# A change to a kernel

A Trainium2 kernel in Tile. Each change is traced through the code before it is run; then its result is given, and at the end why.

## The inputs

From the reference program:

~~~python
D_MODEL = 2048
BATCH = 1
SEQ = 256
DEPTH = 1
POOL_WIDTH = 1024
POOL_GROUPS = 4
POOL_WINDOWS = (2, 4, 8, 16)
POOL_GROUP_DIM = POOL_WIDTH // POOL_GROUPS
CONF_WIDTH = 1024
CONF_KERNEL = 31
SCONV_WIDTH = 1024
SCONV_KERNEL = 3
N_BRANCH = 3
OFF_POOL = POOL_WIDTH
OFF_CONF = OFF_POOL + 2 * CONF_WIDTH
OFF_SCONV = OFF_CONF + 3 * SCONV_WIDTH
D_IN = OFF_SCONV + N_BRANCH * D_MODEL
D_FF = 5504
FFN_KERNEL = 3
EPS = 1e-6
kernel_name = 'hybrid_pool_conformer_shortconv_block'
_drawn_inputs = setup_inputs
def setup_inputs(seed: int = 0) -> dict:
    key = jax.random.key(seed)
    ks = jax.random.split(key, 24)
    L, D = DEPTH, D_MODEL
    nrm = lambda k, shape, fan: jax.random.normal(k, shape, jnp.float32) * (fan ** -0.5)
    gain = lambda k, shape: 1.0 + 0.05 * jax.random.normal(k, shape, jnp.float32)
    small = lambda k, shape: 0.02 * jax.random.normal(k, shape, jnp.float32)
    return {
        'x': jax.random.normal(ks[0], (BATCH, SEQ, D), jnp.float32),
        'norm1_g': gain(ks[1], (L, D)),
        'w_in': nrm(ks[2], (L, D, D_IN), D),
        'gate_b': small(ks[3], (L, N_BRANCH * D)),
        'pool_w': nrm(ks[4], (L, POOL_GROUPS, POOL_GROUP_DIM, POOL_GROUP_DIM), POOL_GROUP_DIM),
        'pool_scale': gain(ks[5], (L, POOL_WIDTH)),
        'pool_proj': nrm(ks[6], (L, POOL_WIDTH, D), POOL_WIDTH),
        'conf_conv_w': nrm(ks[7], (L, CONF_KERNEL, CONF_WIDTH), CONF_KERNEL),
        'conf_conv_b': small(ks[8], (L, CONF_WIDTH)),
        'conf_ln_g': gain(ks[9], (L, CONF_WIDTH)),
        'conf_ln_b': small(ks[10], (L, CONF_WIDTH)),
        'conf_proj': nrm(ks[11], (L, CONF_WIDTH, D), CONF_WIDTH),
        'sconv_w': nrm(ks[12], (L, SCONV_KERNEL, SCONV_WIDTH), SCONV_KERNEL),
        'sconv_proj': nrm(ks[13], (L, SCONV_WIDTH, D), SCONV_WIDTH),
        'w_o': nrm(ks[14], (L, D, D), D),
        'norm2_g': gain(ks[15], (L, D)),
        'ffn_up': nrm(ks[16], (L, D, 2 * D_FF), D),
        'ffn_conv_w': nrm(ks[17], (L, FFN_KERNEL, 2 * D_FF), FFN_KERNEL),
        'ffn_down': nrm(ks[18], (L, D_FF, D), D_FF),
        'final_g': gain(ks[19], (D,)),
    }
def setup_inputs(seed=0):
    import zlib
    import numpy as np
    out = dict(_drawn_inputs(seed))
    spreads = {}
    factors = {'gate_b': 8.0,
     'pool_scale': 2.673,
     'conf_conv_b': 4.905,
     'conf_ln_g': 3.379,
     'conf_ln_b': 8.0,
     'norm2_g': 2.854}
    for name, (base, spread) in spreads.items():
        noise = np.random.default_rng([zlib.crc32(name.encode()), seed]).standard_normal(out[name].shape)
        drawn = base * np.exp(spread * noise) if base else spread * noise
        out[name] = __import__('jax').numpy.asarray(drawn.astype(out[name].dtype))
    for name, factor in factors.items():
        out[name] = (out[name] * factor).astype(out[name].dtype)
    return out
~~~

## The kernel

This version passes the check below.

~~~python
from collections import deque
from contextlib import ExitStack
import numpy as np
import concourse.bass as bass
import concourse.tile as tile
from concourse import mybir
from concourse.masks import make_identity
from concourse._compat import with_exitstack
F32 = mybir.dt.float32
F32R = mybir.dt.float32r
AF = mybir.ActivationFunctionType
ALU = mybir.AluOpType
PSUM = bass.MemoryType.PSUM
P = 128
S = 256
D = 2048
KD = D // P
W = 1024
KW = W // P
FF = 5504
KF = FF // P
EPS = 1e-6
CK = 31
POOL_WINDOWS = (2, 4, 8, 16)
_SIZES = (
    ("g1", KD), ("gate_b", 3 * KD), ("pool_scale", KW), ("conf_w", KW * CK), ("conf_b", KW),
    ("ln_g", KW), ("ln_b", KW), ("sconv_w", KW * 3), ("g2", KD), ("ffn_w", 2 * KF * 3),
)
VOFF, NV = {}, 0
for _n, _s in _SIZES:
    VOFF[_n] = NV
    NV += _s
@with_exitstack
def hybrid_block(ctx: ExitStack, tc, xT, x, vec, w_in, pool_w, pool_p, conf_p, sconv_p, w_o, up, down, fg, out):
    nc = tc.nc
    const = ctx.enter_context(tc.tile_pool(name="const", bufs=1))
    wp = ctx.enter_context(tc.tile_pool(name="wp", bufs=3))
    hp = ctx.enter_context(tc.tile_pool(name="hp", bufs=1))
    psg = ctx.enter_context(tc.tile_pool(name="psg", bufs=3, space=PSUM))
    psm = ctx.enter_context(tc.tile_pool(name="psm", bufs=2, space=PSUM))
    def load_raw(src):
        raw = wp.tile([P, 1024], F32, name="raw", bufs=5)
        n = 1
        for d in src.shape[1:]:
            n *= d
        v = raw[:, 0:n]
        if len(src.shape) == 3:
            v = v.rearrange("p (a b) -> p a b", a=src.shape[1])
        nc.sync.dma_start(v, src)
        return v, n
    def load_w(src, dst=None):
        raw, n = load_raw(src)
        kt = src.shape[1]
        if dst is None:
            wh = wp.tile([P, 1024], F32R, name="wh")
            wl = wp.tile([P, 1024], F32R, name="wl")
            dst = [w[:, 0:n].rearrange("p (a b) -> p a b", a=kt) for w in (wh, wl)]
        nc.scalar.copy(dst[0], raw)
        nc.vector.tensor_sub(dst[1], raw, dst[0].bitcast(F32))
        return dst
    posts = deque()
    background = deque()
    def run_posts():
        while posts:
            posts.popleft()()
    def tick(n=1):
        for _ in range(min(n, len(background))):
            background.popleft()()
    def gemm_t(src, act, nk, kt=4, ticks=0, at=1, before=None):
        ps = psg.tile([P, 2, 512], F32, name="g")
        for i, k0 in enumerate(range(0, nk, kt)):
            n = min(kt, nk - k0)
            if before is not None:
                before(k0, n)
            wh, wl = load_w(src[:, k0:k0 + n, :])
            for kk in range(n):
                for j in range(2):
                    nc.tensor.matmul(ps[:, j, :], lhsT=wh[:, kk, j * P:(j + 1) * P], rhs=act[:, k0 + kk, :],
                                     start=(k0 + kk == 0), stop=False)
            for kk in range(n):
                for j in range(2):
                    nc.tensor.matmul(ps[:, j, 0:S], lhsT=wl[:, kk, j * P:(j + 1) * P], rhs=act[:, k0 + kk, 0:S],
                                     start=False, stop=(k0 + kk == nk - 1))
            if i == at or k0 + n == nk:
                run_posts()
            tick(ticks)
        return ps
    def first_weights(src, n=2):
        return [load_w(src[:, 2 * i:2 * i + 2, :]) for i in range(n)]
    def gemm_n(src, act, nk, kt=2, ahead=(), last=None, finish=None):
        ps = psg.tile([P, 2, 512], F32, name="g")
        def products(ts, k0, wh, wl):
            n = wh.shape[1]
            for kk in range(n):
                k = k0 + kk
                for t in ts:
                    nc.tensor.matmul(ps[:, t, :], lhsT=act[:, k, t * P:(t + 1) * P], rhs=wh[:, kk, :],
                                     start=(k == 0), stop=False)
                    nc.tensor.matmul(ps[:, t, :], lhsT=act[:, k, S + t * P:S + (t + 1) * P], rhs=wh[:, kk, :],
                                     start=False, stop=False)
            for kk in range(n):
                k = k0 + kk
                for t in ts:
                    nc.tensor.matmul(ps[:, t, :], lhsT=act[:, k, t * P:(t + 1) * P], rhs=wl[:, kk, :],
                                     start=False, stop=(k == nk - 1))
        nb = nk - (8 if last is not None else 0)
        for i, k0 in enumerate(range(0, nb, kt)):
            n = min(kt, nb - k0)
            products((0, 1), k0, *(ahead[i] if i < len(ahead) else load_w(src[:, k0:k0 + n, :])))
            if i == 1:
                run_posts()
        if last is not None:
            chunks = [(k0, load_w(src[:, k0:k0 + 2, :], [last[:, o + k0 - nb:o + k0 - nb + 2, :] for o in (0, 8)]))
                      for k0 in range(nb, nk, 2)]
            for t in range(2):
                for k0, w in chunks:
                    products((t,), k0, *w)
                finish(t, ps)
        return ps
    def fold(ps, pool, out=None, scale=None, bufs=2):
        b = pool.tile([P, 2, S], F32, name="fold_b", bufs=2)
        nc.scalar.copy(b, ps[:, :, S:2 * S])
        if out is None:
            out = pool.tile([P, 2, S], F32, name="fold_o", bufs=bufs)
        nc.vector.tensor_add(out, ps[:, :, 0:S], b)
        if scale is not None:
            nc.vector.tensor_mul(out, out, scale.unsqueeze(1).broadcast_to([P, 2, S]))
        return out
    def split(dst, src):
        nc.scalar.copy(dst[:, :, 0:S], src)
        nc.vector.tensor_sub(dst[:, :, S:2 * S], src, dst[:, :, 0:S].bitcast(F32))
    def rstd_of(ss, width, name):
        r = const.tile([P, 2], F32, name=name)
        nc.vector.tensor_scalar(r, ss, 1.0 / width, EPS, op0=ALU.mult, op1=ALU.add)
        nc.gpsimd.tensor_tensor(r, r, neg_half, op=ALU.pow)
        return r
    def spread(col, dst):
        ps = psm.tile([P, 512], F32, name="m")
        bc = const.tile([P, 2, P], F32, name="bc")
        for t in range(2):
            nc.vector.tensor_scalar_mul(bc[:, t, :], ones, col[:, t:t + 1])
        for t in range(2):
            nc.tensor.matmul(ps[:, t * P:(t + 1) * P], lhsT=bc[:, t, :], rhs=ident, start=True, stop=True)
        nc.scalar.copy(dst, ps[:, 0:S])
    hT = hp.tile([P, KD, 2 * S], F32R, name="hT")
    g1 = const.tile([P, KD], F32, name="g1")
    nc.scalar.dma_start(g1, vec[:, 0:KD])
    vecs = const.tile([P, NV], F32, name="vecs")
    def V(name, i, n=1):
        o = VOFF[name] + i
        return vecs[:, o:o + n]
    ident = const.tile([P, P], F32, name="ident")
    make_identity(nc, ident)
    ones = const.tile([P, P], F32, name="ones")
    nc.gpsimd.memset(ones, 1.0)
    neg_half = const.tile([P, 2], F32, name="neg_half")
    nc.gpsimd.memset(neg_half, -0.5)
    rcount = const.tile([P, 2, 16], F32, name="rcount")
    for i in range(16):
        nc.gpsimd.memset(rcount[:, :, i:i + 1], float(np.float32(1.0) / np.float32(i + 1)))
    rstd2 = const.tile([P, S], F32, name="rstd2")
    mix = ctx.enter_context(ExitStack())
    brp = mix.enter_context(tc.tile_pool(name="brp", bufs=1))
    bA = brp.tile([P, KW, 2 * S], F32R, name="bA")
    bB = brp.tile([P, KW, 2 * S], F32R, name="bB")
    bC = brp.tile([P, KW, 2 * S], F32R, name="bC")
    mp = mix.enter_context(tc.tile_pool(name="mp", bufs=1))
    VP = S + CK - 1
    NCW = KW * (VP + S)
    cw = mp.tile([P, KD * 2 * S], F32, name="confwork", tag="M")
    vpad = cw[:, 0:KW * VP].rearrange("p (c s) -> p c s", c=KW)
    acc = cw[:, KW * VP:NCW].rearrange("p (c s) -> p c s", c=KW)
    lnp = mix.enter_context(tc.tile_pool(name="lnp", bufs=1))
    zstack = mix.enter_context(ExitStack())
    zp = zstack.enter_context(tc.tile_pool(name="zp", bufs=2))
    held = {}
    rstd1 = lnp.tile([P, S], F32, name="rstd1")
    rstd1sq = lnp.tile([P, S], F32, name="rstd1sq")
    ss1 = const.tile([P, 2], F32, name="ss1")
    def load_h(k0, n):
        raw, _ = load_raw(xT[:, k0:k0 + n, :])
        for kk in range(n):
            k = k0 + kk
            nc.scalar.activation(hT[:, k, 0:S], raw[:, kk, :], AF.Copy, scale=g1[:, k:k + 1])
            nc.vector.scalar_tensor_tensor(hT[:, k, S:2 * S], raw[:, kk, :], g1[:, k:k + 1], hT[:, k, 0:S].bitcast(F32),
                                           op0=ALU.mult, op1=ALU.subtract)
    def load_x0():
        held["x0"] = x0 = zp.tile([P, 2, D], F32, name="x0", tag="L", bufs=1)
        nc.sync.dma_start(vecs, vec)
        for t in range(2):
            nc.sync.dma_start(x0[:, t, :], x[t * P:(t + 1) * P, :])
    def row_sums(t):
        nc.scalar.activation(bB[:, 0:4, :], held["x0"][:, t, :].rearrange("p (a b) -> p a b", a=4), AF.Square,
                             accum_out=ss1[:, t:t + 1])
    def first_rstd():
        spread(rstd_of(ss1, D, "r1"), rstd1)
        nc.vector.tensor_mul(rstd1sq, rstd1, rstd1)
    def conv_tap(c, j):
        def go():
            src = vpad[:, c, j:j + S]
            w = V("conf_w", c * CK + j)
            if j == 0:
                nc.scalar.activation(acc[:, c, :], src, AF.Identity, bias=V("conf_b", c), scale=w)
            else:
                nc.vector.scalar_tensor_tensor(acc[:, c, :], src, w, acc[:, c, :], op0=ALU.mult, op1=ALU.add)
        return go
    def token_sums(src, dst):
        ps = psm.tile([P, 512], F32, name="m")
        for t in range(2):
            for c in range(KW):
                nc.tensor.matmul(ps[:, t:t + 1], lhsT=src[:, c, t * P:(t + 1) * P], rhs=ones[:, 0:1],
                                 start=(c == 0), stop=(c == KW - 1))
        nc.scalar.copy(dst, ps[:, 0:2])
    ln_sum = const.tile([P, 2], F32, name="ln_sum")
    ln_sq = const.tile([P, 2], F32, name="ln_sq")
    ln_mean = const.tile([P, 2], F32, name="ln_mean")
    ln_row = lnp.tile([P, S], F32, name="ln_row")
    ln_rrow = lnp.tile([P, S], F32, name="ln_rrow")
    def ln_1():
        token_sums(acc, ln_sum)
        nc.vector.tensor_scalar_mul(ln_mean, ln_sum, 1.0 / W)
        spread(ln_mean, ln_row)
    def ln_2(h):
        def go():
            a = acc[:, 4 * h:4 * h + 4, :]
            nc.vector.tensor_sub(a, a, ln_row.unsqueeze(1).broadcast_to([P, 4, S]))
            nc.scalar.activation(vpad[:, 4 * h:4 * h + 4, 0:S], a, AF.Square)
        return go
    def ln_3():
        token_sums(vpad, ln_sq)
        spread(rstd_of(ln_sq, W, "ln_r"), ln_rrow)
    def ln_4(h):
        def go():
            a = acc[:, 4 * h:4 * h + 4, :]
            nc.vector.tensor_mul(a, a, ln_rrow.unsqueeze(1).broadcast_to([P, 4, S]))
        return go
    def ln_5(i):
        def go():
            a = acc[:, 2 * i:2 * i + 2, :]
            sg = lnp.tile([P, 2, S], F32, name="lsig")
            for j in range(2):
                c = 2 * i + j
                nc.scalar.activation(sg[:, j, :], acc[:, c, :], AF.Sigmoid, bias=V("ln_b", c), scale=V("ln_g", c))
                nc.vector.tensor_scalar(acc[:, c, :], acc[:, c, :], V("ln_g", c), V("ln_b", c),
                                        op0=ALU.mult, op1=ALU.add)
            nc.vector.tensor_mul(a, a, sg)
            split(bB[:, 2 * i:2 * i + 2, :], a)
        return go
    OFF_CONF, OFF_SCONV = 4, 12
    def z_group(g, fn, **kw):
        ps = gemm_t(w_in[g], hT, KD, **kw)
        posts.append(lambda: fn(ps))
    def conf_val(ps):
        held["val"] = fold(ps, zp, scale=rstd1)
    def conf_gate(i):
        def go(ps):
            gte = fold(ps, zp, scale=rstd1)
            nc.scalar.activation(gte, gte, AF.Sigmoid)
            nc.vector.tensor_mul(vpad[:, 2 * i:2 * i + 2, CK - 1:VP], held["val"], gte)
            for j in range(CK):
                background.append(conv_tap(2 * i, j))
                background.append(conv_tap(2 * i + 1, j))
        return go
    nc.gpsimd.memset(vpad[:, :, 0:CK - 1], 0.0)
    for i in range(4):
        if i == 0:
            background.extend([lambda: None, load_x0, lambda: None, lambda: None, lambda: None, lambda: None,
                               lambda: row_sums(0), lambda: row_sums(1), first_rstd])
            z_group(OFF_CONF, conf_val, kt=2, ticks=1, before=load_h)
        else:
            z_group(OFF_CONF + i, conf_val, ticks=1)
        z_group(OFF_CONF + 4 + i, conf_gate(i), ticks=1)
    pl = zp.tile([P, KW, 2 * S], F32R, name="pl", tag="L", bufs=1)
    UP = S + 16
    def pool_group(i, win):
        def go(ps):
            u = zp.tile([P, 2, UP], F32, name="u", bufs=1)
            nc.gpsimd.memset(u[:, :, 0:16], 0.0)
            fold(ps, zp, out=u[:, :, 16:UP], scale=rstd1)
            cur, sh = u, 1
            while sh < win:
                nxt = zp.tile([P, 2, UP], F32, name="us", bufs=2)
                nc.vector.tensor_add(nxt[:, :, 2 * sh - 1:UP], cur[:, :, 2 * sh - 1:UP], cur[:, :, sh - 1:UP - sh])
                cur, sh = nxt, 2 * sh
            pooled = zp.tile([P, 2, S], F32, name="fold_o")
            ud = u[:, :, 16:UP]
            nc.vector.scalar_tensor_tensor(pooled, cur[:, :, 16:UP], 1.0 / win, ud, op0=ALU.mult, op1=ALU.subtract)
            n = win - 1
            nc.vector.tensor_mul(pooled[:, :, 0:n], cur[:, :, 16:16 + n], rcount[:, :, 0:n])
            nc.vector.tensor_sub(pooled[:, :, 0:n], pooled[:, :, 0:n], ud[:, :, 0:n])
            split(pl[:, 2 * i:2 * i + 2, :], pooled)
        return go
    for i, win in enumerate(POOL_WINDOWS):
        z_group(i, pool_group(i, win), ticks=1)
    def sconv_c(ps):
        held["c"] = fold(ps, zp)
    def sconv_h(ps):
        pp = zp.tile([P, 2, UP], F32, name="pp", tag="u", bufs=1)[:, :, 0:S + 2]
        hsv = fold(ps, zp)
        nc.gpsimd.memset(pp[:, :, 0:2], 0.0)
        nc.vector.tensor_mul(hsv, hsv, held["c"])
        nc.vector.tensor_mul(pp[:, :, 2:S + 2], hsv, rstd1sq.unsqueeze(1).broadcast_to([P, 2, S]))
        held["pp"] = pp
    def sconv_b(i):
        def go(ps):
            pp = held["pp"]
            bgv = fold(ps, zp, scale=rstd1)
            cv = zp.tile([P, 2, UP], F32, name="cv", tag="us")[:, :, 0:S]
            for j in range(2):
                c = 3 * (2 * i + j)
                nc.scalar.activation(cv[:, j, :], pp[:, j, 0:S], AF.Copy, scale=V("sconv_w", c))
                for q in (1, 2):
                    nc.vector.scalar_tensor_tensor(cv[:, j, :], pp[:, j, q:q + S], V("sconv_w", c + q),
                                                   cv[:, j, :], op0=ALU.mult, op1=ALU.add)
            nc.vector.tensor_mul(cv, cv, bgv)
            split(bC[:, 2 * i:2 * i + 2, :], cv)
        return go
    def pool_mix(g, ps):
        def go():
            b = zp.tile([P, 2, S], F32, name="fold_b")
            for j in range(2):
                sc = V("pool_scale", 2 * g + j)
                nc.scalar.activation(b[:, j, :], ps[:, j, S:2 * S], AF.Copy, scale=sc)
                nc.vector.scalar_tensor_tensor(b[:, j, :], ps[:, j, 0:S], sc, b[:, j, :], op0=ALU.mult, op1=ALU.add)
            split(bA[:, 2 * g:2 * g + 2, :], b)
        return go
    for i in range(4):
        z_group(OFF_SCONV + 4 + i, sconv_c, ticks=1)
        z_group(OFF_SCONV + 8 + i, sconv_h, ticks=1)
        z_group(OFF_SCONV + i, sconv_b(i), ticks=1)
        posts.append(pool_mix(i, gemm_t(pool_w[i], pl[:, 2 * i:2 * i + 2, :], 2)))
    background.append(ln_1)
    background.extend([ln_2(0), ln_2(1), ln_3, ln_4(0), ln_4(1)])
    background.extend(ln_5(i) for i in range(4))
    total = zp.tile([P, KD, S], F32, name="total", tag="L", bufs=1)
    def gate(b, n, ps):
        def go():
            sg = fold(ps, zp, scale=rstd1)
            for j in range(2):
                nc.scalar.activation(sg[:, j, :], sg[:, j, :], AF.Sigmoid, bias=V("gate_b", KD * b + 2 * n + j))
            held["sg"] = sg
        return go
    def add_branch(b, n, ps):
        def go():
            tot = total[:, 2 * n:2 * n + 2, :]
            sg = held["sg"]
            if b == 0:
                fold(ps, zp, out=tot)
                nc.vector.tensor_mul(tot, tot, sg)
            else:
                br = fold(ps, zp)
                nc.vector.tensor_mul(br, br, sg)
                nc.vector.tensor_add(tot, tot, br)
            if b == 1:
                split(held["merged"][:, 2 * n:2 * n + 2, :], tot)
        return go
    def branch(b, n, proj, act, ticks=0):
        posts.append(gate(b, n, gemm_t(w_in[24 + 8 * b + n], hT, KD, ticks=ticks)))
        posts.append(add_branch(b, n, gemm_t(proj[n], act, KW, ticks=ticks)))
    for n in range(8):
        branch(0, n, pool_p, bA, 2)
        branch(2, n, sconv_p, bC, 2)
    tick(len(background))
    held["merged"] = merged = mp.tile([P, KD, 2 * S], F32R, name="merged", tag="M")
    for n in range(8):
        branch(1, n, conf_p, bB)
    ahead = first_weights(w_o[0])
    run_posts()
    zstack.close()
    xp = ctx.enter_context(tc.tile_pool(name="x1", bufs=1, side="right"))
    x1 = xp.tile([P, 2, D], F32, name="x1")
    nc.sync.dma_start(x1, x.rearrange("(t p) d -> p t d", p=P))
    scratch = xp.tile([P, 512], F32, name="scratch")
    ss2 = const.tile([P, 2, 4], F32, name="ss2")
    sst = const.tile([P, 2], F32, name="sst")
    def residual(ps, xs, ss):
        nc.vector.tensor_add(xs, ps, xs)
        nc.scalar.activation(scratch, xs, AF.Square, accum_out=ss)
    h2 = hp.tile([P, KD, 2 * S], F32R, name="hT")
    def norm_chunk(n, ps):
        def go():
            for t in range(2):
                residual(ps[:, t, :], x1[:, t, 512 * n:512 * n + 512], ss2[:, t, n:n + 1])
            for q in range(2):
                pt = psm.tile([P, 512], F32, name="m")
                for r in range(2):
                    k = 4 * n + 2 * q + r
                    for t in range(2):
                        nc.tensor.transpose(pt[:, r * S + t * P:r * S + (t + 1) * P], x1[:, t, k * P:(k + 1) * P], ident)
                for r in range(2):
                    k = 4 * n + 2 * q + r
                    v = pt[:, r * S:(r + 1) * S]
                    nc.scalar.activation(h2[:, k, 0:S], v, AF.Copy, scale=V("g2", k))
                    nc.vector.scalar_tensor_tensor(h2[:, k, S:2 * S], v, V("g2", k), h2[:, k, 0:S].bitcast(F32),
                                                   op0=ALU.mult, op1=ALU.subtract)
        return go
    def second_rstd():
        nc.vector.reduce_sum(sst, ss2, axis=mybir.AxisListType.X)
        spread(rstd_of(sst, D, "r2"), rstd2)
    for n in range(4):
        posts.append(norm_chunk(n, gemm_n(w_o[n], merged, KD, ahead=ahead)))
        ahead = ()
    mix.close()
    fpool = ctx.enter_context(tc.tile_pool(name="fp", bufs=1))
    fa = fpool.tile([P, KF, 2 * S], F32R, name="fa")
    background.extend([lambda: None, lambda: None, second_rstd])
    with tc.tile_pool(name="up", bufs=2) as upp:
        def up_group(j, ps):
            def go():
                sp = upp.tile([P, 2, S + 2], F32, name="sp")
                nc.gpsimd.memset(sp[:, :, 0:2], 0.0)
                fold(ps, upp, out=sp[:, :, 2:S + 2], scale=rstd2)
                cv = upp.tile([P, 2, S], F32, name="cv")
                for h in range(2):
                    c = 3 * (h * KF + j)
                    nc.scalar.activation(cv[:, h, :], sp[:, h, 0:S], AF.Copy, scale=V("ffn_w", c))
                    for q in (1, 2):
                        nc.vector.scalar_tensor_tensor(cv[:, h, :], sp[:, h, q:q + S], V("ffn_w", c + q), cv[:, h, :],
                                                       op0=ALU.mult, op1=ALU.add)
                nc.scalar.activation(cv[:, 0, :], cv[:, 0, :], AF.Silu)
                nc.vector.tensor_mul(cv[:, 0, :], cv[:, 0, :], cv[:, 1, :])
                split(fa[:, j:j + 1, :], cv[:, 0:1, :])
            return go
        for j in range(KF):
            posts.append(up_group(j, gemm_t(up[j], h2, KD, at=0 if j == 0 else 1, ticks=1)))
        ahead = first_weights(down[0])
        run_posts()
    ss3 = const.tile([P, 2, 4], F32, name="ss3")
    part = const.tile([P, 2], F32, name="part")
    fin = ctx.enter_context(tc.tile_pool(name="fin", bufs=1))
    fgb = fin.tile([P, D], F32, name="fgb")
    nc.sync.dma_start(fgb, fg.broadcast_to([P, D]))
    ov = out.rearrange("(t p) d -> p t d", p=P)
    def take(n, ps):
        def go():
            for t in range(2):
                residual(ps[:, t, :], x1[:, t, 512 * n:512 * n + 512], ss3[:, t, n:n + 1])
            xs = x1[:, :, 512 * n:512 * n + 512]
            nc.vector.tensor_mul(xs, xs, fgb[:, 512 * n:512 * n + 512].unsqueeze(1).broadcast_to([P, 2, 512]))
            if n == 2:
                nc.vector.reduce_sum(part, ss3[:, :, 0:3], axis=mybir.AxisListType.X)
                nc.vector.tensor_scalar(part, part, 1.0 / D, EPS, op0=ALU.mult, op1=ALU.add)
        return go
    def finish(t, ps):
        r = const.tile([P, 1], F32, name=f"r3{t}")
        residual(ps[:, t, :], x1[:, t, 1536:D], ss3[:, t, 3:4])
        nc.vector.tensor_scalar(r, ss3[:, t, 3:4], 1.0 / D, part[:, t:t + 1], op0=ALU.mult, op1=ALU.add)
        nc.gpsimd.tensor_tensor(r, r, neg_half[:, 0:1], op=ALU.pow)
        nc.scalar.activation(x1[:, t, 0:768], x1[:, t, 0:768], AF.Copy, scale=r)
        nc.scalar.dma_start(ov[:, t, 0:768], x1[:, t, 0:768])
        nc.vector.tensor_scalar_mul(x1[:, t, 768:1536], x1[:, t, 768:1536], r)
        nc.sync.dma_start(ov[:, t, 768:1536], x1[:, t, 768:1536])
        nc.vector.scalar_tensor_tensor(x1[:, t, 1536:D], x1[:, t, 1536:D], r, fgb[:, 1536:D], op0=ALU.mult, op1=ALU.mult)
        nc.sync.dma_start(ov[:, t, 1536:D], x1[:, t, 1536:D])
    for n in range(3):
        posts.append(take(n, gemm_n(down[n], fa, KF, ahead=ahead)))
        ahead = ()
    room = hp.tile([P, 16, 512], F32R, name="hT")
    gemm_n(down[3], fa, KF, last=room, finish=finish)
def _tiles(w, width):
    k, n = w.shape
    return np.ascontiguousarray(w.reshape(k // P, P, n // width, width).transpose(2, 1, 0, 3))
def _cols(v):
    v = v.reshape(-1, v.shape[-1])
    r, c = v.shape
    return v.reshape(r, c // P, P).transpose(2, 1, 0).reshape(P, -1)
def kernel(**inputs):
    import concourse.bacc as _bacc
    import concourse.tile as _tile
    from concourse.bass_utils import run_bass_kernel_spmd as _run
    a = {k: np.asarray(v) for k, v in inputs.items()}
    x = np.ascontiguousarray(a["x"][0])
    up = a["ffn_up"][0].reshape(D, 2, KF, P).transpose(0, 2, 1, 3).reshape(D, 2 * FF)
    arrays = {
        "xT": np.ascontiguousarray(x.T.reshape(KD, P, S).transpose(1, 0, 2)),
        "x": x,
        "vec": np.ascontiguousarray(np.concatenate([_cols(v) for v in (
            a["norm1_g"][0], a["gate_b"][0], a["pool_scale"][0], a["conf_conv_w"][0], a["conf_conv_b"][0],
            a["conf_ln_g"][0], a["conf_ln_b"][0], a["sconv_w"][0], a["norm2_g"][0], a["ffn_conv_w"][0])], axis=1)),
        "w_in": _tiles(a["w_in"][0], 256),
        "pool_w": np.ascontiguousarray(a["pool_w"][0].reshape(4, 2, P, 256).transpose(0, 2, 1, 3)),
        "pool_p": _tiles(a["pool_proj"][0], 256),
        "conf_p": _tiles(a["conf_proj"][0], 256),
        "sconv_p": _tiles(a["sconv_proj"][0], 256),
        "w_o": _tiles(a["w_o"][0], 512),
        "up": _tiles(up, 256),
        "down": _tiles(a["ffn_down"][0], 512),
        "fg": np.ascontiguousarray(a["final_g"].reshape(1, D)),
    }
    nc = _bacc.Bacc("TRN2", target_bir_lowering=False, num_devices=1)
    args = [nc.dram_tensor(f"in_{k}", v.shape, mybir.dt.from_np(v.dtype), kind="ExternalInput").ap() for k, v in arrays.items()]
    args.append(nc.dram_tensor("out_0", (S, D), F32, kind="ExternalOutput").ap())
    with _tile.TileContext(nc) as tc:
        hybrid_block(tc, *args)
    r = _run(nc, [{f"in_{k}": v for k, v in arrays.items()}], core_ids=[0])
    return r.results[0]["out_0"].reshape(1, S, D)
~~~

## The check

Each version is built for the chip and then run in the instruction-level simulator with its race detector on. The run must end, and the outputs must be finite and agree with the reference within bounds. A version can fail by a data race, a semaphore race, a deadlock, NaN or inf, wrong values, a read of memory that it has not written, or a refusal by the build. The simulator fills memory that was never written with NaN and refuses most reads of bytes that still belong to an earlier tile. Tile gives a tile its slot at its first write; tiles of one tag take their slots in the order in which the code first writes them, while other ready work may be reordered; a deadlock over slots is found when the kernel is built.

## Change 1, to the kernel above

~~~diff
--- before.py
+++ after.py
@@ -1,3 +1,4 @@
+import math
 from collections import deque
 from contextlib import ExitStack
 import numpy as np
@@ -38,15 +39,14 @@
     hp = ctx.enter_context(tc.tile_pool(name="hp", bufs=1))
     psg = ctx.enter_context(tc.tile_pool(name="psg", bufs=3, space=PSUM))
     psm = ctx.enter_context(tc.tile_pool(name="psm", bufs=2, space=PSUM))
+    held = {}
     def load_raw(src):
         raw = wp.tile([P, 1024], F32, name="raw", bufs=5)
-        n = 1
-        for d in src.shape[1:]:
-            n *= d
+        n = math.prod(src.shape[1:])
         v = raw[:, 0:n]
         if len(src.shape) == 3:
             v = v.rearrange("p (a b) -> p a b", a=src.shape[1])
-        nc.sync.dma_start(v, src)
+        held["load"] = nc.sync.dma_start(v, src).ins
         return v, n
     def load_w(src, dst=None):
         raw, n = load_raw(src)
@@ -56,20 +56,26 @@
             wl = wp.tile([P, 1024], F32R, name="wl")
             dst = [w[:, 0:n].rearrange("p (a b) -> p a b", a=kt) for w in (wh, wl)]
         nc.scalar.copy(dst[0], raw)
-        nc.vector.tensor_sub(dst[1], raw, dst[0].bitcast(F32))
+        held["split"] = nc.vector.tensor_sub(dst[1], raw, dst[0].bitcast(F32)).ins
         return dst
     posts = deque()
     background = deque()
+    due = [0]
     def run_posts():
         while posts:
             posts.popleft()()
-    def tick(n=1):
-        for _ in range(min(n, len(background))):
-            background.popleft()()
-    def gemm_t(src, act, nk, kt=4, ticks=0, at=1, before=None):
+    def pause(n):
+        return [lambda: None] * n
+    def tick(n):
+        due[0] += n
+        while due[0] >= 1 and background:
+            due[0] -= 1
+            with tc.issue_after(held["split"]):
+                background.popleft()()
+    def gemm_t(src, act, nk, ticks=0, at=1, cuts=None, before=None):
         ps = psg.tile([P, 2, 512], F32, name="g")
-        for i, k0 in enumerate(range(0, nk, kt)):
-            n = min(kt, nk - k0)
+        cuts = cuts or [(k0, min(4, nk - k0)) for k0 in range(0, nk, 4)]
+        for i, (k0, n) in enumerate(cuts):
             if before is not None:
                 before(k0, n)
             wh, wl = load_w(src[:, k0:k0 + n, :])
@@ -81,27 +87,31 @@
                 for j in range(2):
                     nc.tensor.matmul(ps[:, j, 0:S], lhsT=wl[:, kk, j * P:(j + 1) * P], rhs=act[:, k0 + kk, 0:S],
                                      start=False, stop=(k0 + kk == nk - 1))
-            if i == at or k0 + n == nk:
+            tick(ticks)
+            if at is not None and i == min(at, len(cuts) - 1):
                 run_posts()
-            tick(ticks)
         return ps
     def first_weights(src, n=2):
         return [load_w(src[:, 2 * i:2 * i + 2, :]) for i in range(n)]
     def gemm_n(src, act, nk, kt=2, ahead=(), last=None, finish=None):
-        ps = psg.tile([P, 2, 512], F32, name="g")
+        if last is None:
+            ps = psg.tile([P, 2, 512], F32, name="g")
+            out = [ps[:, t, :] for t in range(2)]
+        else:
+            out = [psm.tile([P, 512], F32, name="m") for t in range(2)]
         def products(ts, k0, wh, wl):
             n = wh.shape[1]
             for kk in range(n):
                 k = k0 + kk
                 for t in ts:
-                    nc.tensor.matmul(ps[:, t, :], lhsT=act[:, k, t * P:(t + 1) * P], rhs=wh[:, kk, :],
+                    nc.tensor.matmul(out[t], lhsT=act[:, k, t * P:(t + 1) * P], rhs=wh[:, kk, :],
                                      start=(k == 0), stop=False)
-                    nc.tensor.matmul(ps[:, t, :], lhsT=act[:, k, S + t * P:S + (t + 1) * P], rhs=wh[:, kk, :],
+                    nc.tensor.matmul(out[t], lhsT=act[:, k, S + t * P:S + (t + 1) * P], rhs=wh[:, kk, :],
                                      start=False, stop=False)
             for kk in range(n):
                 k = k0 + kk
                 for t in ts:
-                    nc.tensor.matmul(ps[:, t, :], lhsT=act[:, k, t * P:(t + 1) * P], rhs=wl[:, kk, :],
+                    nc.tensor.matmul(out[t], lhsT=act[:, k, t * P:(t + 1) * P], rhs=wl[:, kk, :],
                                      start=False, stop=(k == nk - 1))
         nb = nk - (8 if last is not None else 0)
         for i, k0 in enumerate(range(0, nb, kt)):
@@ -115,8 +125,8 @@
             for t in range(2):
                 for k0, w in chunks:
                     products((t,), k0, *w)
-                finish(t, ps)
-        return ps
+                finish(t, out[t])
+        return out
     def fold(ps, pool, out=None, scale=None, bufs=2):
         b = pool.tile([P, 2, S], F32, name="fold_b", bufs=2)
         nc.scalar.copy(b, ps[:, :, S:2 * S])
@@ -153,6 +163,8 @@
     make_identity(nc, ident)
     ones = const.tile([P, P], F32, name="ones")
     nc.gpsimd.memset(ones, 1.0)
+    warm = const.tile([P, 1], F32, name="warm")
+    nc.scalar.activation(warm, ones[:, 0:1], AF.Sigmoid)
     neg_half = const.tile([P, 2], F32, name="neg_half")
     nc.gpsimd.memset(neg_half, -0.5)
     rcount = const.tile([P, 2, 16], F32, name="rcount")
@@ -173,10 +185,10 @@
     lnp = mix.enter_context(tc.tile_pool(name="lnp", bufs=1))
     zstack = mix.enter_context(ExitStack())
     zp = zstack.enter_context(tc.tile_pool(name="zp", bufs=2))
-    held = {}
     rstd1 = lnp.tile([P, S], F32, name="rstd1")
     rstd1sq = lnp.tile([P, S], F32, name="rstd1sq")
-    ss1 = const.tile([P, 2], F32, name="ss1")
+    ss1 = const.tile([P, 2, 2], F32, name="ss1")
+    sst1 = const.tile([P, 2], F32, name="sst1")
     def load_h(k0, n):
         raw, _ = load_raw(xT[:, k0:k0 + n, :])
         for kk in range(n):
@@ -184,16 +196,18 @@
             nc.scalar.activation(hT[:, k, 0:S], raw[:, kk, :], AF.Copy, scale=g1[:, k:k + 1])
             nc.vector.scalar_tensor_tensor(hT[:, k, S:2 * S], raw[:, kk, :], g1[:, k:k + 1], hT[:, k, 0:S].bitcast(F32),
                                            op0=ALU.mult, op1=ALU.subtract)
-    def load_x0():
-        held["x0"] = x0 = zp.tile([P, 2, D], F32, name="x0", tag="L", bufs=1)
-        nc.sync.dma_start(vecs, vec)
-        for t in range(2):
-            nc.sync.dma_start(x0[:, t, :], x[t * P:(t + 1) * P, :])
-    def row_sums(t):
-        nc.scalar.activation(bB[:, 0:4, :], held["x0"][:, t, :].rearrange("p (a b) -> p a b", a=4), AF.Square,
-                             accum_out=ss1[:, t:t + 1])
+    def row_sums(i):
+        t, h = divmod(i, 2)
+        raw, _ = load_raw(x[t * P:(t + 1) * P, 1024 * h:1024 * (h + 1)])
+        nc.scalar.activation(bB[:, 0:2, :], raw.rearrange("p (a b) -> p a b", a=2), AF.Square, accum_out=ss1[:, t, h:h + 1])
+    def load_vecs():
+        with tc.issue_after(held["load"]):
+            nc.sync.dma_start(vecs, vec)
+    def mean_squares():
+        nc.vector.reduce_sum(sst1, ss1, axis=mybir.AxisListType.X)
+        held["r1"] = rstd_of(sst1, D, "r1")
     def first_rstd():
-        spread(rstd_of(ss1, D, "r1"), rstd1)
+        spread(held["r1"], rstd1)
         nc.vector.tensor_mul(rstd1sq, rstd1, rstd1)
     def conv_tap(c, j):
         def go():
@@ -204,22 +218,18 @@
             else:
                 nc.vector.scalar_tensor_tensor(acc[:, c, :], src, w, acc[:, c, :], op0=ALU.mult, op1=ALU.add)
         return go
-    def token_sums(src, dst):
-        ps = psm.tile([P, 512], F32, name="m")
-        for t in range(2):
-            for c in range(KW):
-                nc.tensor.matmul(ps[:, t:t + 1], lhsT=src[:, c, t * P:(t + 1) * P], rhs=ones[:, 0:1],
-                                 start=(c == 0), stop=(c == KW - 1))
-        nc.scalar.copy(dst, ps[:, 0:2])
-    ln_sum = const.tile([P, 2], F32, name="ln_sum")
-    ln_sq = const.tile([P, 2], F32, name="ln_sq")
-    ln_mean = const.tile([P, 2], F32, name="ln_mean")
     ln_row = lnp.tile([P, S], F32, name="ln_row")
     ln_rrow = lnp.tile([P, S], F32, name="ln_rrow")
+    def channel_sum(src):
+        for h in (4, 2, 1):
+            nc.gpsimd.tensor_add(vpad[:, 0:h, 0:S], src[:, 0:h, :], src[:, h:2 * h, :])
+            src = vpad[:, :, 0:S]
+    def token_row(dst):
+        ps = psm.tile([P, 512], F32, name="m")
+        nc.tensor.matmul(ps[:, 0:S], lhsT=ones, rhs=vpad[:, 0, 0:S], start=True, stop=True)
+        nc.scalar.activation(dst, ps[:, 0:S], AF.Copy, scale=1.0 / W)
     def ln_1():
-        token_sums(acc, ln_sum)
-        nc.vector.tensor_scalar_mul(ln_mean, ln_sum, 1.0 / W)
-        spread(ln_mean, ln_row)
+        channel_sum(acc)
     def ln_2(h):
         def go():
             a = acc[:, 4 * h:4 * h + 4, :]
@@ -227,8 +237,14 @@
             nc.scalar.activation(vpad[:, 4 * h:4 * h + 4, 0:S], a, AF.Square)
         return go
     def ln_3():
-        token_sums(vpad, ln_sq)
-        spread(rstd_of(ln_sq, W, "ln_r"), ln_rrow)
+        channel_sum(vpad[:, :, 0:S])
+    def ln_mean_squares():
+        ps = psm.tile([P, 512], F32, name="m")
+        for t in range(2):
+            nc.tensor.matmul(ps[:, t:t + 1], lhsT=vpad[:, 0, t * P:(t + 1) * P], rhs=ones[:, 0:1], start=True, stop=True)
+        held["ln_r"] = rstd_of(ps[:, 0:2], W, "ln_r")
+    def ln_rstd():
+        spread(held["ln_r"], ln_rrow)
     def ln_4(h):
         def go():
             a = acc[:, 4 * h:4 * h + 4, :]
@@ -262,14 +278,15 @@
                 background.append(conv_tap(2 * i + 1, j))
         return go
     nc.gpsimd.memset(vpad[:, :, 0:CK - 1], 0.0)
-    for i in range(4):
-        if i == 0:
-            background.extend([lambda: None, load_x0, lambda: None, lambda: None, lambda: None, lambda: None,
-                               lambda: row_sums(0), lambda: row_sums(1), first_rstd])
-            z_group(OFF_CONF, conf_val, kt=2, ticks=1, before=load_h)
-        else:
-            z_group(OFF_CONF + i, conf_val, ticks=1)
-        z_group(OFF_CONF + 4 + i, conf_gate(i), ticks=1)
+    z_group(OFF_CONF, conf_val, before=load_h, cuts=[(0, 1), (1, 1), *((k, 2) for k in range(2, KD, 2))])
+    background.extend([*pause(1), lambda: row_sums(0), lambda: row_sums(1), lambda: row_sums(2)])
+    z_group(OFF_CONF + 4, conf_gate(0), ticks=1, at=None)
+    background.extend([lambda: row_sums(3), load_vecs, mean_squares, first_rstd])
+    z_group(OFF_CONF + 1, conf_val, ticks=1, at=3)
+    z_group(OFF_CONF + 5, conf_gate(1), ticks=1.5)
+    for i in (2, 3):
+        z_group(OFF_CONF + i, conf_val, ticks=1.5)
+        z_group(OFF_CONF + 4 + i, conf_gate(i), ticks=1.5)
     pl = zp.tile([P, KW, 2 * S], F32R, name="pl", tag="L", bufs=1)
     UP = S + 16
     def pool_group(i, win):
@@ -291,7 +308,7 @@
             split(pl[:, 2 * i:2 * i + 2, :], pooled)
         return go
     for i, win in enumerate(POOL_WINDOWS):
-        z_group(i, pool_group(i, win), ticks=1)
+        z_group(i, pool_group(i, win))
     def sconv_c(ps):
         held["c"] = fold(ps, zp)
     def sconv_h(ps):
@@ -325,13 +342,14 @@
             split(bA[:, 2 * g:2 * g + 2, :], b)
         return go
     for i in range(4):
-        z_group(OFF_SCONV + 4 + i, sconv_c, ticks=1)
-        z_group(OFF_SCONV + 8 + i, sconv_h, ticks=1)
-        z_group(OFF_SCONV + i, sconv_b(i), ticks=1)
-        posts.append(pool_mix(i, gemm_t(pool_w[i], pl[:, 2 * i:2 * i + 2, :], 2)))
-    background.append(ln_1)
-    background.extend([ln_2(0), ln_2(1), ln_3, ln_4(0), ln_4(1)])
-    background.extend(ln_5(i) for i in range(4))
+        z_group(OFF_SCONV + 4 + i, sconv_c, ticks=1.5)
+        z_group(OFF_SCONV + 8 + i, sconv_h, ticks=1.5)
+        z_group(OFF_SCONV + i, sconv_b(i), ticks=1.5)
+        posts.append(pool_mix(i, gemm_t(pool_w[i], pl[:, 2 * i:2 * i + 2, :], 2, at=None)))
+    background.extend([ln_1, *pause(6), lambda: token_row(ln_row), *pause(1), ln_2(0), *pause(1), ln_2(1), *pause(1),
+                       ln_3, *pause(6), ln_mean_squares, *pause(1), ln_rstd, *pause(1), ln_4(0), *pause(1), ln_4(1)])
+    for i in range(4):
+        background.extend([*pause(1), ln_5(i)])
     total = zp.tile([P, KD, S], F32, name="total", tag="L", bufs=1)
     def gate(b, n, ps):
         def go():
@@ -380,7 +398,7 @@
     def norm_chunk(n, ps):
         def go():
             for t in range(2):
-                residual(ps[:, t, :], x1[:, t, 512 * n:512 * n + 512], ss2[:, t, n:n + 1])
+                residual(ps[t], x1[:, t, 512 * n:512 * n + 512], ss2[:, t, n:n + 1])
             for q in range(2):
                 pt = psm.tile([P, 512], F32, name="m")
                 for r in range(2):
@@ -394,16 +412,18 @@
                     nc.vector.scalar_tensor_tensor(h2[:, k, S:2 * S], v, V("g2", k), h2[:, k, 0:S].bitcast(F32),
                                                    op0=ALU.mult, op1=ALU.subtract)
         return go
+    def second_mean_squares():
+        nc.vector.reduce_sum(sst, ss2, axis=mybir.AxisListType.X)
+        held["r2"] = rstd_of(sst, D, "r2")
     def second_rstd():
-        nc.vector.reduce_sum(sst, ss2, axis=mybir.AxisListType.X)
-        spread(rstd_of(sst, D, "r2"), rstd2)
+        spread(held["r2"], rstd2)
     for n in range(4):
         posts.append(norm_chunk(n, gemm_n(w_o[n], merged, KD, ahead=ahead)))
         ahead = ()
     mix.close()
     fpool = ctx.enter_context(tc.tile_pool(name="fp", bufs=1))
     fa = fpool.tile([P, KF, 2 * S], F32R, name="fa")
-    background.extend([lambda: None, lambda: None, second_rstd])
+    background.extend([*pause(1), second_mean_squares, second_rstd])
     with tc.tile_pool(name="up", bufs=2) as upp:
         def up_group(j, ps):
             def go():
@@ -434,7 +454,7 @@
     def take(n, ps):
         def go():
             for t in range(2):
-                residual(ps[:, t, :], x1[:, t, 512 * n:512 * n + 512], ss3[:, t, n:n + 1])
+                residual(ps[t], x1[:, t, 512 * n:512 * n + 512], ss3[:, t, n:n + 1])
             xs = x1[:, :, 512 * n:512 * n + 512]
             nc.vector.tensor_mul(xs, xs, fgb[:, 512 * n:512 * n + 512].unsqueeze(1).broadcast_to([P, 2, 512]))
             if n == 2:
@@ -443,7 +463,7 @@
         return go
     def finish(t, ps):
         r = const.tile([P, 1], F32, name=f"r3{t}")
-        residual(ps[:, t, :], x1[:, t, 1536:D], ss3[:, t, 3:4])
+        residual(ps, x1[:, t, 1536:D], ss3[:, t, 3:4])
         nc.vector.tensor_scalar(r, ss3[:, t, 3:4], 1.0 / D, part[:, t:t + 1], op0=ALU.mult, op1=ALU.add)
         nc.gpsimd.tensor_tensor(r, r, neg_half[:, 0:1], op=ALU.pow)
         nc.scalar.activation(x1[:, t, 0:768], x1[:, t, 0:768], AF.Copy, scale=r)
~~~

### Trace

**Step 1. Hunks in order.**
- `import math`; `held` moves up; `load_raw` stores `held["load"]`, and `load_w` stores `held["split"]`.
- `due`, `pause` and a new `tick` that carries a balance and wraps each item in `tc.issue_after`.
- `gemm_t`: `cuts` replaces `kt`. `tick` now comes before `run_posts`, posts run at one trip only, and `at=None` skips them.
- `gemm_n`: the last product uses two `psm` tiles "m" instead of one `psg` tile, and returns a list.
- `warm`: a Sigmoid on `ones`.
- `ss1` becomes [P,2,2]; `sst1` is new; `row_sums` runs in quarters through `raw`; `load_vecs`, `mean_squares` and `first_rstd` are separate.
- Layer norm: `channel_sum` on GpSimd in `vpad`, plus `token_row`, `ln_mean_squares` and `ln_rstd`.
- The conformer, pool and sconv loops get new tick rates, and the `ln` queue gets pauses.
- `second_rstd` is split in two, with `pause(1)` in front. `residual` takes `ps[t]`.

**Step 2. Names and operands.** Is `held["split"]` set before the first popped item? The first item pops in the second group, after `load_w` has run, so it is. `row_sums(i)` passes a 2-D source [128,1024]; `math.prod((1024,))` is 1024, which fits `raw`. The Square output is `bB[:, 0:2, :]`, 1024 elements, and matches. `bB` gets its real contents later, from `split` in `ln_5`. `warm` reads `ones` after its memset.

**Step 3. Opening groups.** Group 0 has cuts (0,1),(1,1),(2,2)...(14,2), which cover 16, with no posts and `due`=0. The queue is then pause, rs0, rs1, rs2, and group 4 has 4 ticks, leaving it empty with `due`=0. `at=None` keeps `conf_val(ps0)` and `conf_gate(ps1)` waiting. Next come rs3, load_vecs, mean_squares and first_rstd. Group CONF+1 allocates the third `psg` slot. Its trips 0..3 pop all four items, and at i=3 the tick precedes `run_posts`, so `rstd1` is written before `fold(..., scale=rstd1)`. All four parts of `ss1` are written before `reduce_sum(sst1, ss1)`. `vecs` is loaded before the first tap. This part closes.

**Step 4. PSUM slots with `at=None` at the pool mix.** The waiting tiles are those of `sconv_b` and `pool_mix`, and the next `sconv_c` product takes the third slot. Its trip 1 runs both posts, which frees two slots. There is no cycle. `pool_mix(3)` runs at trip 1 of the first gate product, before `pool_p` reads `bA`. `held["c"]` and `held["pp"]` keep their order, because the deque is first in, first out.

**Step 5. Layer norm.** `channel_sum` writes `vpad[:, 0:h, 0:S]` with h=4,2,1. The output equals the first input exactly and never overlaps the second. SBUF operands are legal for GpSimd. The taps are queued ahead of `ln_1`, so the reads of `vpad` come first. `token_row` multiplies an all-ones [128,128] by channel sums, so every partition gets the token total; the factor 1/W gives the mean. `ln_mean_squares` puts two complete single-matmul groups in separate columns of one bank. The Trainium skill's PSUM page says `first_mm` clears bits, not data, so column 0 survives the second start. `rstd_of` reads it on VectorE, with one PSUM input.

**Step 6. Does the balance in `due` stay at zero?** `tick` does `due[0] += n` and subtracts only while `background` is non-empty; nothing resets it. A surplus persists.
- Taps: 4 × 2 × 31 = 248.
- CONF+5, +2, +6, +3, +7: 5 groups × 4 trips × 1.5 = 30 pops.
- Pool groups: `ticks=0`, so none.
- Sconv: 12 groups × 6 = 72; the `pool_w` products use 0.
- Remaining: 248 − 102 = 146, `due`=0. The queue was never empty after trip 3 of CONF+1, so every tick was spent.
- `ln` items up to `ln_3`, exclusive: 1+6+1+1+1+1+1+1 = 13. From `ln_3` to `ln_4(1)`: 1+6+1+1+1+1+1+1+1 = 14. The `ln_5` part: 8. Sum 35.
- Queue: 146 + 35 = 181.

**Step 7. Branch loop.** `branch(..., 2)` gives 4 trips × 2 = 8 for `w_in` (KD=16) and 2 trips × 2 = 4 for the projection (KW=8), 12 in all. Two branches for each of eight n give 16 × 12 = 192 credits against 181 items. The first branch pops 12 and a middle one 12. The last, starting after 15 × 12 = 180, finds one item left: it pops at the first tick, and the other 11 credits stay. `tick(len(background))` adds 0. `due[0]` = 11. `bB` is complete before `conf_p`, which closes that side.

**Step 8. Who meets the 11 credits?** `branch(1, n, ...)` calls `tick(0)` with an empty queue, so nothing changes. `gemm_n` does not tick. Then `background.extend([*pause(1), second_mean_squares, second_rstd])`. In `gemm_t(up[0], h2, KD, at=0, ticks=1)`, trip i=0 runs `tick(ticks)`: `due` becomes 12 and the loop pops all three items at once. Only afterwards does `run_posts()` run.

**Step 9. What is still in `posts`?** `gemm_n(w_o[3])` ran `norm_chunk(2)` at its i==1, and `norm_chunk(3)` was appended after it returned. No `run_posts` stands between that and up trip 0. Thus `nc.vector.reduce_sum(sst, ss2, ...)` is traced before `residual(..., ss2[:, t, 3:4])` of chunk 3. `ss2` is a fresh `const` tile [P,2,4] with no memset, and only columns 0..2 have a writer. Dependencies follow trace order, so the later write becomes a write after this read and cannot supply it. With one item per trip, the pause would have taken trip 0 and the sum trip 1, after the post; the surplus defeats that spacing.

**Step 10. Remaining places.** In the last `gemm_n`, two "m" tiles fill both `psm` slots; no later `psm` user exists, and each bank has its own `start=(k == 0)`. `finish(t, out[t])` passes the [P,512] tile to `residual(ps, ...)`, so the shapes agree. `take` and `norm_chunk` index lists of `ps[:, t, :]`, which fit.

**Step 11. Weighing.** The early part and the layer norm hold. The fault in step 9 is fixed by trace order and is met on every schedule: column 3 of `ss2` is read for both t before anything writes it. The bytes were never owned by another tile, so they would hold the NaN fill, which would then spread through `rstd2`. The cause and first event is the read of unwritten memory; NaN is its consequence. The forecast is a failure as a read of never-written memory, with NaN as the second naming.

Verdict before the run: it reads memory that it has not written, or goes out of bounds (chance of passing: 4 in 100).

### Result

The version read memory that it had not written, or went out of bounds.

~~~text
RuntimeError: Attempt to read data for sbuf tensor ss2_6537 (id: 966) accessed memory that's partially uninitialized
~~~

## Trying a fix

Steps 8 and 9 found this fault: the message's partially uninitialized `ss2_6537` is `ss2`, lacking column 3 when the 11 leftover credits let `second_mean_squares` run early. A repair must discard credits once `background` is empty; doing so in `tick` covers every later queue.

~~~diff
--- before.py
+++ after.py
@@ -73,4 +73,6 @@
             with tc.issue_after(held["split"]):
                 background.popleft()()
+        if not background:
+            due[0] = 0
     def gemm_t(src, act, nk, ticks=0, at=1, cuts=None, before=None):
         ps = psg.tile([P, 2, 512], F32, name="g")
~~~

At up trip 0 one credit takes the pause, then `run_posts` traces chunk 3; trips 1 and 2 take the sum and `spread`, before `up_group(0)` reads `rstd2`. Earlier queues empty with no credit left, and fractional credits survive while items remain. The 181 items still fit in 192 credits. No tile is added; the remaining risk is a fault later in the run that this one hid, which seems small. Chance of passing: 91 in 100.

The patched version passed the check.

The pass confirms that the leftover credits were the cause. The patch cures the fault and gives up only surplus credits, so no part of the change is undone; the patched version was not run on a chip.

The forecast's "Earlier queues empty with no credit left" is false for the branch queue. The 181st item takes one of its tick's two credits, so one is left and cleared, and the ten that follow are cleared as they arrive. "A repair must discard credits" is too strict: a call of `run_posts()` before the queue is refilled would also trace chunk 3 ahead of the sum (not run).

## Why change 1 failed

The deciding rule comes from how Tile tracks dependencies and from the check: trace order sets the dependency, so a read traced before its writer gets no data from it, and a VectorE read such as this `reduce_sum` may not take unwritten bytes.

In the first kernel `tick` kept no balance, ran after `run_posts`, and two empty items stood before `second_rstd`.

A chip would be harmed: `rstd2` would be formed from leftover bytes in place of the last chunk's squares (not run).

The trace in hindsight. The forecast was right, and by the real cause. Steps 6 to 9 decided it, and their numbers recount.

Step 5 is false in one place: "The output equals the first input exactly". In `channel_sum(acc)` the h=4 addition reads two parts of `acc` and writes `vpad`; the words hold for h=2 and h=1, and for all three in `ln_3`. Its finding of no harmful overlap stands.

The pass of the patched version supports, within the simulator, the closures of steps 3, 4, 5 and 10, whose lines the patch leaves alone. No run showed a second fault.

To carry over. When a change gives a work-queue pacer a carried balance, count credits against items up to the point where the queue runs empty, then see what the surplus releases at the next refill, and whether the producer of its data is still waiting in another queue.
